# A change to a kernel

A Trainium2 kernel in Tile. Each change is traced through the code before it is run; then its result is given, and at the end why.

## The inputs

From the reference program:

~~~python
D_MODEL = 2048
BATCH = 1
SEQ = 512
DEPTH = 1
GMLP_WIDTH = 1024
GMLP_GROUPS = 8
GMLP_GROUP_DIM = GMLP_WIDTH // GMLP_GROUPS
CHUNK = 128
ATTN_HEADS = 8
HEAD_DIM = 128
ATTN_WIDTH = ATTN_HEADS * HEAD_DIM
Q_LORA_RANK = 512
IDX_HEADS = 16
IDX_HEAD_DIM = 64
IDX_ROPE_DIM = 32
INDEX_TOPK = 256
QUERY_BLOCK = 128
ROPE_THETA = 10000.0
FFN_HIDDEN = -(-8 * D_MODEL // (3 * 256)) * 256
N_MOD = 6
NORM_EPS = 1e-6
COL_UV = 0
COL_QLAT = COL_UV + 2 * GMLP_WIDTH
COL_K = COL_QLAT + Q_LORA_RANK
COL_V = COL_K + ATTN_WIDTH
COL_KIDX = COL_V + ATTN_WIDTH
COL_IDXW = COL_KIDX + IDX_HEAD_DIM
COL_GATE = COL_IDXW + IDX_HEADS
IN_COLS = COL_GATE + 2 * D_MODEL
kernel_name = "hybrid_gmlp_dsa_gated_block"
_drawn_inputs = setup_inputs
def setup_inputs(seed: int = 0) -> dict:
    key = jax.random.key(seed)
    ks = iter(jax.random.split(key, 32))
    f32 = jnp.float32
    def nrm(shape, scale):
        return jax.random.normal(next(ks), shape, f32) * scale
    def gain(shape):
        return 1.0 + 0.1 * jax.random.normal(next(ks), shape, f32)
    L = DEPTH
    return {
        "x": nrm((BATCH, SEQ, D_MODEL), 1.0),
        "c": nrm((BATCH, D_MODEL), 1.0),
        "w_mod": nrm((L, D_MODEL, N_MOD * D_MODEL), 0.5 * D_MODEL ** -0.5),
        "b_mod": nrm((L, N_MOD * D_MODEL), 0.01),
        "g_pre_mix": gain((L, D_MODEL)),
        "g_post_mix": gain((L, D_MODEL)),
        "w_in": nrm((L, D_MODEL, IN_COLS), D_MODEL ** -0.5),
        "gmlp_ln_g": gain((L, GMLP_WIDTH)),
        "gmlp_ln_b": nrm((L, GMLP_WIDTH), 0.02),
        "gmlp_w_s": nrm((L, GMLP_GROUPS, CHUNK, CHUNK), CHUNK ** -0.5),
        "gmlp_b_s": gain((L, GMLP_GROUPS, CHUNK)),
        "q_lat_norm_g": gain((L, Q_LORA_RANK)),
        "w_q_up": nrm((L, Q_LORA_RANK, ATTN_WIDTH), Q_LORA_RANK ** -0.5),
        "w_qidx_up": nrm((L, Q_LORA_RANK, IDX_HEADS * IDX_HEAD_DIM), Q_LORA_RANK ** -0.5),
        "kidx_ln_g": gain((L, IDX_HEAD_DIM)),
        "kidx_ln_b": nrm((L, IDX_HEAD_DIM), 0.02),
        "w_proj_a": nrm((L, GMLP_WIDTH, D_MODEL), GMLP_WIDTH ** -0.5),
        "w_proj_b": nrm((L, ATTN_WIDTH, D_MODEL), ATTN_WIDTH ** -0.5),
        "w_out": nrm((L, D_MODEL, D_MODEL), D_MODEL ** -0.5),
        "g_pre_ffn": gain((L, D_MODEL)),
        "g_post_ffn": gain((L, D_MODEL)),
        "w_ffn_gate": nrm((L, D_MODEL, FFN_HIDDEN), D_MODEL ** -0.5),
        "w_ffn_up": nrm((L, D_MODEL, FFN_HIDDEN), D_MODEL ** -0.5),
        "w_ffn_down": nrm((L, FFN_HIDDEN, D_MODEL), FFN_HIDDEN ** -0.5),
    }
def setup_inputs(seed=0):
    import zlib
    import numpy as np
    out = dict(_drawn_inputs(seed))
    spreads = {}
    factors = {'b_mod': 3.15,
     'gmlp_ln_b': 21.95,
     'q_lat_norm_g': 2.831,
     'kidx_ln_g': 3.442,
     'kidx_ln_b': 8.0,
     'gmlp_ln_g': 2.705}
    for name, (base, spread) in spreads.items():
        noise = np.random.default_rng([zlib.crc32(name.encode()), seed]).standard_normal(out[name].shape)
        drawn = base * np.exp(spread * noise) if base else spread * noise
        out[name] = __import__('jax').numpy.asarray(drawn.astype(out[name].dtype))
    for name, factor in factors.items():
        out[name] = (out[name] * factor).astype(out[name].dtype)
    return out
~~~

## The kernel

This version passes the check below. Parts that the changes do not touch are left out, as marked.

~~~python
from contextlib import ExitStack
import numpy as np
import concourse.bass as bass
import concourse.tile as tile
from concourse import mybir
from concourse.masks import make_identity
F32 = mybir.dt.float32
F32R = mybir.dt.float32r
I32 = mybir.dt.int32
AF = mybir.ActivationFunctionType
ALU = mybir.AluOpType
AX = mybir.AxisListType
P = 128
S = 512
D = 2048
KD = D // P
FF = 5632
KF = FF // P
H = 8
HI = 16
HT = 256
EPS = 1e-6
FILL = -3.3e38
# ... lines 24 to 35 stand in the diff
class Side:
    def __init__(self, name, gen):
        self.name, self.gen, self.hold, self.ready, self.done = name, gen, 0, 0.0, False
        self.kind, self.arg = "ev", 0.0
        self.advance()
    def advance(self):
        try:
            self.kind, self.arg = next(self.gen)
# ... lines 44 to 51 stand in the diff
        ctx.enter_context(tc.manual_schedule())
        body(ctx, tc, nc, a, out)
def body(ctx, tc, nc, a, out):
    PSUM = bass.MemoryType.PSUM
    sy, gq = nc.sync, nc.gpsimd
    def tt(o, x, y, op):
        nc.vector.tensor_tensor(out=o, in0=x, in1=y, op=op)
    def ts(o, x, s1, op0, s2=None, op1=None):
        kw = {} if op1 is None else {"op1": op1}
        nc.vector.tensor_scalar(out=o, in0=x, scalar1=s1, scalar2=s2, op0=op0, **kw)
    def stt(o, x, s, y, op0, op1, **kw):
        nc.vector.scalar_tensor_tensor(out=o, in0=x, scalar=s, in1=y, op0=op0, op1=op1, **kw)
    def act(o, x, f, **kw):
        nc.scalar.activation(o, x, f, **kw)
    def f32(t):
        return t.bitcast(F32)
    def split(src, h, l):
        nc.scalar.copy(h, src)
        tt(l, src, f32(h), ALU.subtract)
    def pool(name, side="left", **kw):
        return tc.alloc_tile_pool(name=name, bufs=1, side=side, **kw)
    const = ctx.enter_context(tc.tile_pool(name="const", bufs=1))
    wp = ctx.enter_context(tc.tile_pool(name="wp", bufs=1))
    pp = ctx.enter_context(tc.tile_pool(name="pp", bufs=1, space=PSUM))
    drp = ctx.enter_context(tc.tile_pool(name="drp", bufs=1, space=bass.MemoryType.DRAM))
    def ps_mm(name="ps"):
        return pp.tile([P, 512], F32, name=name, tag="mm", bufs=4)
    def ps_aux(name="pa"):
        return pp.tile([P, 512], F32, name=name, tag="aux", bufs=4)
    def banks(name):
        return [ps_mm(name) if i < 4 else ps_aux(name) for i in range(8)]
    plan = []
    side = []
    loaded, parts = {}, {}
    now = {"pe": 0.0, "ve": 0.0}
    def start(name, gen):
        side.append(Side(name, gen))
        side[-1].ready = max(now["ve"], now["pe"]) + 1.0
        side.sort(key=lambda s: s.name in ("mods", "index"))
    def drain(*names):
        for s in list(side):
            while s.name in names and not s.done:
                if s.kind == "ev":
                    now["ve"] += s.arg
                if s.kind == "pe":
                    s.hold = s.arg[1] if isinstance(s.arg, tuple) else s.arg
                if s.kind == "wait":
                    for o in side:
                        if o is not s and not o.done:
                            now["ve"] += o.arg if o.kind == "ev" else 0.0
                            o.hold = o.arg[1] if isinstance(o.arg, tuple) else o.hold
# ... lines 103 to 112 stand in the diff
        if not stream and i < len(plan) and i not in loaded:
            fetch(i)
    stream, used = [], {"row": 0}
    def pump():
        while stream:
            what, i = stream[0]
            if what == "w":
                if i >= 3 and i - 3 not in parts:
                    return
                fetch(i)
            else:
                if len(mods.raw) >= used["row"] + 3:
# ... lines 125 to 155 stand in the diff
                while not s.done and s.kind != "pe" and now["ve"] < now["pe"] - EV_SLACK:
                    now["ve"] += s.arg
                    s.ready, s.hold = now["ve"], 0
                    kind = s.kind
                    s.advance()
                    if kind != "ev":
                        break
            st.mm(*parts[i])
            free = 4 - sum(s.hold for s in side)
            for s in list(side):
                least, most = s.arg if s.kind == "pe" and isinstance(s.arg, tuple) else (s.arg, s.arg)
                if not s.done and s.kind == "pe" and least <= free and s.ready <= now["pe"] - PE_SLACK:
                    s.hold = min(free, most)
                    free -= s.hold
                    now["pe"] += 0.5 * s.hold
# ... lines 171 to 177 stand in the diff
        nc.tensor.matmul(ps, wl, xh, start=first, stop=False)
        nc.tensor.matmul(ps, wh, xh, start=False, stop=False)
        nc.tensor.matmul(ps, wh, xl, start=False, stop=last)
    def nat3(ps, xh, xl, wh, wl, first, last):
        nc.tensor.matmul(ps, xl, wh, start=first, stop=False)
        nc.tensor.matmul(ps, xh, wh, start=False, stop=False)
        nc.tensor.matmul(ps, xh, wl, start=False, stop=last)
    ident = const.tile([P, P], F32, name="ident")
    make_identity(nc, ident)
    ones = const.tile([P, P], F32, name="ones")
    nc.vector.memset(ones, 1.0)
    eps = const.tile([P, 1], F32, name="eps")
    nc.vector.memset(eps, EPS)
    vec = const.tile([P, N_VEC], F32, name="vec")
    bmod = const.tile([P, 96], F32, name="bmod")
    macc = const.tile([P, 2, 96], F32, name="macc")
    mod = const.tile([P, 96], F32, name="mod")
# ... lines 195 to 200 stand in the diff
    v_d = drp.tile([H, P, 4, P], F32, name="v_d")
    qi_d = drp.tile([3, 4, P, 512], F32R, name="qi_d")
    x1_d = drp.tile([4, P, D], F32, name="x1_d")
    gg_d = drp.tile([32, P], F32, name="gg_d")
    xpool = pool("xpool")
    Xh = xpool.tile([P, 2, KD, HT], F32R, name="Xh")
    Xl = xpool.tile([P, 2, KD, HT], F32R, name="Xl")
    def two(t):
        return t.rearrange("p (a t) -> p a t", a=2)
    def xm(t, k):
        return t[:, :, k, :]
    def xs(t, k, tok):
        return t[:, tok // 2, k, (tok % 2) * P:(tok % 2) * P + P]
# ... lines 214 to 228 left out
    class Mods:
        def __init__(self, name, side_, queue, bufs):
            self.pool, self.queue, self.bufs = pool(name, side_), queue, bufs
            self.cb = self.pool.tile([P, D], F32, name="cb")
            self.raw = {}
        def load(self, i):
            self.raw[i] = []
            for hf in range(2):
                w = self.pool.tile([P, 1024], F32, name="modw", tag="modw", bufs=self.bufs)
                self.queue.dma_start(w, a["w_mod"][i, :, hf * 1024:(hf + 1) * 1024])
                self.raw[i].append(w)
# ... lines 240 to 242 left out
        def end(self, i):
            stt(mod[:, i:i + 1], macc[:, 0, i:i + 1], macc[:, 1, i:i + 1], bmod[:, i:i + 1], ALU.add, ALU.add)
        def gen(self, rows, cost=2.0):
# ... lines 246 to 264 left out
    def row(i):
# ... lines 266 to 270 left out
    def begin():
# ... lines 272 to 292 left out
        sums = [u[:, 4, :], u[:, 5, :]]
# ... lines 294 to 314 left out
        act(xk(k), xk(k), AF.Identity, bias=mod[:, k:k + 1], scale=gsm[:, k:k + 1])
# ... lines 316 to 328 left out
    cur, E = {}, {}
    def natural8(w, key, ks, first, last, post=None, pre=None):
        for k in ks:
            def mm(h, l, k=k):
                if k == first:
                    cur[key] = banks(key)
                for c in range(2):
                    for t in range(4):
                        nat3(cur[key][c * 4 + t], xs(Xh, k, t), xs(Xl, k, t), h[:, c * 512:(c + 1) * 512],
                             l[:, c * 512:(c + 1) * 512], k == first, k == last)
            plan.append(Step(a[w][k], mm, post=post if k == last else None,
                             pre=(lambda k=k: pre(k)) if pre else None))
    def feats8(w, key, ks, first, last, post=None, pre=None):
        for k in ks:
            def mm(h, l, k=k):
                if k == first:
                    cur[key] = banks(key)
                for m in range(8):
                    mm3(two(cur[key][m]), h[:, m * P:(m + 1) * P], l[:, m * P:(m + 1) * P], xm(Xh, k), xm(Xl, k),
                        k == first, k == last)
            plan.append(Step(a[w][k], mm, post=post if k == last else None,
                             pre=(lambda k=k: pre(k)) if pre else None))
    def natural4(src, key, nk, lhs, toks, done, pre=None):
        for kk in range(nk // 2):
            def mm(h, l, kk=kk):
                if kk == 0:
                    cur[key] = {t: ps_mm(key) for t in toks}
                for j in range(2):
                    k = 2 * kk + j
                    for t in toks:
                        xh, xl = lhs(k, t)
                        nat3(cur[key][t], xh, xl, h[:, j * 512:(j + 1) * 512], l[:, j * 512:(j + 1) * 512],
                             k == 0, k == nk - 1)
# ... lines 362 to 364 left out
    def ftile(src, ng, xh, xl, bank, done, m=P, n=S, pre=None):
        key = {}
        for g in range(ng):
            def mm(h, l, g=g):
                if g == 0:
                    key["ps"] = bank()
                o = two(key["ps"][:m]) if n == S else key["ps"][:m, :n]
                for j in range(8):
                    k = g * 8 + j
                    mm3(o, h[:, j * m:(j + 1) * m], l[:, j * m:(j + 1) * m], xh(k), xl(k), k == 0, k == ng * 8 - 1)
            plan.append(Step(src(g), mm, n=8 * m, dur=5.2 * n / S, pre=pre if g == 0 else None,
                             post=(lambda: done(key["ps"])) if g == ng - 1 else None))
# ... lines 377 to 402 left out
        x1, x2 = src[:, :, 0:half], src[:, :, half:2 * half]
# ... lines 404 to 439 left out
        gw["bs"] = g.tile([P, 8, P], F32, name="bs")
        gw["ws"] = g.tile([P, 8, P], F32, name="ws")
# ... lines 442 to 452 left out
        g, ws = gw["p"], gw["ws"]
# ... lines 454 to 488 left out
        g, bs, ws = gw["p"], gw["bs"], gw["ws"]
# ... lines 490 to 502 left out
                t0 = g.tile([P, P], F32, name="t0", tag="t0", bufs=1)
# ... lines 504 to 522 left out
        ql["raw"] = ql["mg"][:3] + [tp.tile([P, S], F32, name="qraw")]
# ... lines 524 to 551 left out
        ftile(lambda g, m=m: a["w_ql"][m, g], 2, hx, lx, ps_mm, ql_done(m), pre=ql_start if m == 0 else None)
    M = {}
# ... lines 554 to 558 left out
        M["bias"] = [b.tile([P, P * (i + 1)], F32, name=f"bias{i}") for i in range(4)]
        kk = M["kkp"] = pool("kkp", "right")
# ... lines 561 to 576 left out
    def ki_done(ps):
        kiT = ql["tp"].tile([P, S], F32, name="kiT", tag="qsq", bufs=1)[:80]
        nc.scalar.copy(kiT, ps[:80])
        def chain():
            while any(s.name in ("sv", "qln") and not s.done for s in side):
                yield "wait", 0.0
# ... lines 583 to 657 left out
    def rope_heads(dst_d, c, last=False):
# ... lines 659 to 724 left out
    def index():
        def me():
            return [s for s in side if s.name == "index"][0]
        while "ki" not in M:
            yield "wait", 0.0
        bias, tri = M["bias"], M["tri"]
# ... lines 731 to 742 left out
        for c in range(2):
            while f"qi{c}" not in M:
                yield "wait", 0.0
# ... lines 746 to 784 left out
    def chunk(w, c, nk, lhs, toks, done, pre=None):
        natural4(lambda kk: a[w][c, kk], f"{w}{c}", nk, lhs, toks, done, pre)
    G = {}
    def g_start():
        yield "ev", 0.0
        while any(s.name in ("rope", "kt") and not s.done for s in side):
            yield "wait", 0.0
# ... lines 792 to 797 left out
        while "indexed" not in M:
            yield "wait", 0.0
# ... lines 800 to 809 left out
    def attention():
        at = G["atp"] = pool("atp", "right")
        bias = M["bias"]
# ... lines 813 to 835 left out
        for s in range(len(units) + 2):
# ... lines 837 to 858 left out
            if s < len(units):
# ... lines 860 to 868 left out
                for j, (i, o) in enumerate(parts_(pr)):
                    w = P * (i + 1)
                    act(sc[:, o:o + w], sc[:, o:o + w], AF.Exp, bias=mx[:, j:j + 1], scale=1.0,
                        accum_out=sm[:, j:j + 1])
# ... lines 873 to 882 left out
    def gate(w, j, dst, pre=None):
        ftile(lambda g: a[w][j, g], 2, hx, lx, ps_mm, lambda ps: act(dst(), ps, AF.Tanh, scale=0.5), pre=pre)
    def project(w, j, dst, pre=None):
        def done(ps):
# ... lines 887 to 890 left out
        ftile(lambda g: a[w][j], 1, lambda k: two(ya["h"][:, k, :]), lambda k: two(ya["l"][:, k, :]), ps_mm, done,
              pre=pre)
# ... lines 893 to 927 left out
    first = True
    for j in list(range(KD - 5, KD)) + list(range(KD - 5)):
        gate("w_gb", j, gb_of(j), pre=b_start if first else None)
        first = False
        if j < KD - 5:
            project("w_proj_b", j, gb_of(j))
    for j in range(KD - 5, KD):
        project("w_proj_b", j, gb_of(j))
    O = {}
    def o_start():
        drain("merge", "mods")
        G["mods"].pool.release()
        G["g2"].release()
        G["gbp"].release()
        G["gap"].release()
# ... lines 943 to 949 stand in the diff
        O["row"] = p.tile([P, D], F32, name="ggrow")
        def rows():
            yield "pe", 1
            pg = ps_aux("pg")
            nc.tensor.transpose(pg[:32, :P], gg, ident)
            yield "ev", 0.1
            e = p.tile([32, P], F32, name="gge")
            nc.scalar.copy(e, pg[:32, :P])
            gq.dma_start(gg_d, e)
            gq.dma_start(O["row"], gg_d[0:16].rearrange("a b -> (a b)").partition_broadcast(P))
        start("rows", rows())
    def mix_start(hf):
        p = O["p"]
        O["mix", hf] = p.tile([P, 2, D], F32, name="mix", tag="mix", bufs=2)
        O["ssq", hf] = p.tile([P, 2, 4], F32, name="ssq", tag="ssq", bufs=2)
    def x_load(hf, i):
        if i == 0:
            drain("mix")
            O["x", hf] = O["p"].tile([P, 2, D], F32, name="xn", tag="xn", bufs=1)
        t, c = i // 4, (i % 4) * 512
        gq.dma_start(O["x", hf][:, t, c:c + 512], a["x"][hf * 2 + t, :, c:c + 512])
    def mix_done(hf, g):
        mix, ssq = O["mix", hf], O["ssq", hf]
# ... lines 973 to 979 stand in the diff
            start("mix", mix_chain(hf))
    def sum_of(ssq, p):
        s = p.tile([P, 1], F32, name="rc", tag="rc", bufs=4)
        nc.vector.reduce_sum(out=s, in_=ssq, axis=AX.X)
        return s
    def root(s):
        act(s, s, AF.Sqrt, bias=eps[:, 0:1], scale=1.0 / D)
    def inv(s):
        nc.vector.reciprocal(out=s, in_=s)
    def mix_chain(hf):
        p, mix, ssq, xn = O["p"], O["mix", hf], O["ssq", hf], O["x", hf]
# ... lines 991 to 993 left out
        def add(t, c):
            stt(part(mix, t, c), part(mix, t, c), r[t], part(xn, t, c), ALU.mult, ALU.add)
        def square(t, c):
            junk = p.tile([P, 1024], F32, name="junk2", tag="junk2", bufs=1)
# ... lines 998 to 1033 left out
        norm(1)
        yield "next", 0.0
        for kk in range(0, KD, 4):
            yield "pe", 2
            pt = [ps_aux("pt") for _ in range(2)]
            for j in range(4):
                for t in range(2):
                    o = (j % 2) * HT + t * P
                    nc.tensor.transpose(pt[j // 2][:, o:o + P], xn[:, t, (kk + j) * P:(kk + j + 1) * P], ident)
# ... lines 1043 to 1053 stand in the diff
                def mm(h, l, hf=hf, g=g, k=k):
                    if k == 0:
                        O["ps"] = {(t, c): ps_mm("po") for t in range(2) for c in range(2)}
                    for t in range(2):
                        for c in range(2):
                            nat3(O["ps"][t, c], xs(Xh, k, hf * 2 + t), xs(Xl, k, hf * 2 + t),
                                 h[:, c * 512:(c + 1) * 512], l[:, c * 512:(c + 1) * 512], k == 0, k == KD - 1)
                def pre(hf=hf, g=g, k=k):
                    if hf == 0 and g == 0 and k == 0:
                        o_start()
                    if g == 0 and k == 8:
                        mix_start(hf)
                    if g == 1 and 4 <= k < 12:
# ... lines 1067 to 1192 stand in the diff
    return np.cos(ang), np.sin(ang)
def _tiles(w, g=8, m=P):
    K, M = w.shape
    return w.reshape(K // (P * g), g, P, M // m, m).transpose(3, 0, 2, 1, 4).reshape(M // m, K // (P * g), P, g * m)
def _col(v, n):
    return np.asarray(v).reshape(n, P).T
def layout(inp):
    g = {k: np.asarray(v) for k, v in inp.items()}
    w = g["w_in"][0]
# ... lines 1202 to 1211 left out
    o["w_ki"] = _tiles(w[:, 4608:4688], 8, 80)[0]
    o["w_k"] = w[:, 2560:3584].reshape(KD, P, 1024)
    o["w_v"] = _tiles(w[:, 3584:4608], 2, 512)
    o["w_gv"] = w[:, 1024:2048].reshape(KD, P, 1024)
    o["w_u"] = w[:, 0:1024].reshape(KD, P, 1024)
    o["w_ga"] = _tiles(w[:, 4688:6736])
    o["w_gb"] = _tiles(w[:, 6736:8784])
    o["w_q"] = _tiles(g["w_q_up"][0], 2, 512)
    o["w_qi"] = _tiles(g["w_qidx_up"][0], 2, 512)
# ... lines 1221 to 1229 stand in the diff
    o["kidx_ln_b"] = g["kidx_ln_b"][0]
    cq, sq = _rope(S, P)
    ci, si = _rope(S, 32)
    for n, v in (("cosq", cq), ("sinq", sq), ("cosi", ci), ("sini", si)):
        o[n] = v.astype(np.float32).reshape(4, P, -1).transpose(1, 0, 2)
    r = np.arange(P)
    o["tri"] = np.where(r[None, :] <= r[:, None], 0.0, NEG).astype(np.float32)
    o["trw"] = np.where(r[:, None] <= r[None, :], 0.0, 1.0).astype(np.float32)
    return {k: np.ascontiguousarray(v) for k, v in o.items()}
# ... lines 1239 to 1253 left out
~~~

## The check

Each version is built for the chip and then run in the instruction-level simulator with its race detector on. The run must end, and the outputs must be finite and agree with the reference within bounds. A version can fail by a data race, a semaphore race, a deadlock, NaN or inf, wrong values, a read of memory that it has not written, or a refusal by the build. The simulator fills memory that was never written with NaN and refuses most reads of bytes that still belong to an earlier tile. Tile gives a tile its slot at its first write; tiles of one tag take their slots in the order in which the code first writes them, while other ready work may be reordered; a deadlock over slots is found when the kernel is built. The race detector takes semaphore waits and drains, with what follows from them, as order. Queue order serves between TensorE's matmuls and transposes, except in the row-tile case below; on another engine it does not order a compute instruction's write after an earlier compute instruction's read, whatever the distance. It also counts as data races, when nothing orders them, two engines on one PSUM bank and 32-partition quadrant, reads included; two matmuls from different row tiles of one tiling mode into one bank and quadrant; and two Pool instructions in which different Q7 cores both read or both write the same 16 partitions, the cores being counted from each operand's start partition. A wait on an engine's compute instruction covers its earlier compute instructions. Most reads of SBUF or PSUM bytes last written under another tensor's name are refused, padding included.

## Change 1, to the kernel above

~~~diff
--- before.py
+++ after.py
@@ -24,12 +24,10 @@
 MARK = -3.4028e38
 NEG = -1e30
 DMA_AHEAD = 4
-SPLIT_AHEAD = 2
-FILL_UNITS = 5
+UNITS = 11
 KA = 5
 PREP_RATE = 0.6
 MODS_M = 18
-LAST = 4
 EV_SLACK = 0.0
 PE_SLACK = 0.3
 V_GPM, V_GOM, V_GPF, V_GOF, V_QG, V_LG, V_LB, N_VEC = 0, 16, 32, 48, 64, 68, 76, 84
@@ -44,8 +42,9 @@
         except StopIteration:
             self.done = True
 class Step:
-    def __init__(self, src, mm, n=1024, dur=5.2, post=None, pre=None, cost=0.0):
+    def __init__(self, src, mm, n=1024, dur=5.2, post=None, pre=None, cost=0.0, fix=None, late=None, ahead=2, far=None):
         self.src, self.mm, self.n, self.dur, self.post, self.pre, self.cost = src, mm, n, dur, post, pre, cost
+        self.fix, self.late, self.ahead, self.far = fix, late, ahead, far
 def build(tc, a, out):
     nc = tc.nc
     with ExitStack() as ctx:
@@ -103,10 +102,30 @@
                             o.advance()
                 s.advance()
         side[:] = [s for s in side if not s.done]
+    def force(name, until):
+        while not until():
+            for s in [s for s in side if s.name == name]:
+                now["ve"] += s.arg if s.kind == "ev" else 0.0
+                if s.kind == "pe":
+                    s.hold = s.arg[1] if isinstance(s.arg, tuple) else s.arg
+                s.advance()
+        side[:] = [s for s in side if not s.done]
     prepared = {"n": 0, "f": 0.0}
+    more = {"F": 1 << 30, "G": 1 << 30}
     def fetch(i):
-        raw = wp.tile([P, 1024], F32, name="wraw", tag="wraw", bufs=3)
-        sy.dma_start(raw[:, :plan[i].n], plan[i].src)
+        o, g = i - more["F"] - 4, i - more["G"] - 6
+        if g >= 0:
+            o = (more["G"] + 2 - more["F"] + g // 9 * 6 + g % 9 - 3) if g % 9 >= 3 else -1
+        if g >= 0 and g % 9 < 3:
+            raw = more["d"].tile([P, 1024], F32, name="draw", tag="draw", bufs=3)
+        elif o >= 0 and o % 6 < 3:
+            raw = more["p"].tile([P, 1024], F32, name="xraw", tag="xraw", bufs=3)
+        else:
+            raw = wp.tile([P, 1024], F32, name="wraw", tag="wraw", bufs=3)
+        if callable(plan[i].src):
+            plan[i].src(raw)
+        else:
+            sy.dma_start(raw[:, :plan[i].n], plan[i].src)
         loaded[i] = raw
     def load(i):
         pump()
@@ -125,31 +144,49 @@
                     return
                 mods.load(i)
             stream.pop(0)
+    fixed = set()
+    def prefix(i):
+        if i < len(plan) and plan[i].fix and i not in fixed:
+            fixed.add(i)
+            load(i)
+            plan[i].fix(i, loaded[i])
     def divide(i):
         if i < len(plan) and i not in parts:
             while i not in loaded:
                 load(i)
             st, raw = plan[i], loaded[i]
-            p, n = (wp, 3) if i < len(plan) - LAST + 3 else (E["p"], LAST - 3)
+            prefix(i)
+            o, g = i - more["F"] - 2, i - more["G"] - 3
+            if g >= 0:
+                o = more["G"] + 1 - more["F"] + g // 8 * 5 + g % 8 - 3
+            p, n = (more["p"], 2) if o >= 0 and o % 5 < 2 else (wp, 3)
+            if g >= 0 and g % 8 < 3:
+                p, n = more["d"], 3
             h = p.tile([P, 1024], F32R, name="wh", tag="wh", bufs=n)
             l = p.tile([P, 1024], F32R, name="wl", tag="wl", bufs=n)
             split(raw[:, :st.n], h[:, :st.n], l[:, :st.n])
             parts[i] = (h, l)
-    def ahead():
+    def ahead(st):
+        if st.far:
+            return st.far
         return DMA_AHEAD if prepared["n"] == KD else DMA_AHEAD - 1
     def run():
-        post, pcost = None, 0.0
+        post, late, pcost = None, None, 0.0
         for i, st in enumerate(plan):
             if post:
                 post()
                 now["ve"] = max(now["ve"], now["pe"]) + pcost
             if st.pre:
                 st.pre()
-            for j in range(i, i + SPLIT_AHEAD + 1):
+            for j in range(i, i + st.ahead + 1):
+                if st.far:
+                    prefix(j + 2)
                 load(j)
                 divide(j)
-            for j in range(i + SPLIT_AHEAD + 1, i + ahead() + 1):
+            for j in range(i + st.ahead + 1, i + ahead(st) + 1):
                 load(j)
+            if late:
+                late()
             now["ve"] = max(now["ve"], now["pe"]) + 1.2
             now["pe"] += st.dur
             for s in list(side):
@@ -171,7 +208,7 @@
                     s.ready = 0.0
                     s.advance()
             side[:] = [s for s in side if not s.done]
-            post, pcost = st.post, st.cost
+            post, late, pcost = st.post, st.late, st.cost
         if post:
             post()
     def mm3(ps, wh, wl, xh, xl, first, last):
@@ -195,6 +232,7 @@
     gsm = const.tile([P, KD], F32, name="gsm")
     gsf = const.tile([P, KD], F32, name="gsf")
     gg = const.tile([P, 32], F32, name="gg")
+    const.tile([P, 64], F32, name="cpad")
     q_d = drp.tile([H, P, S], F32, name="q_d")
     k_d = drp.tile([H, P, S], F32, name="k_d")
     kn_d = drp.tile([8, P, 512], F32, name="kn_d")
@@ -943,7 +981,11 @@
         ql["g0"].release()
         ya["p"].release()
         O["p"] = p = pool("op")
-        O["fp"] = [pool("fp0", "right")]
+        r = O["rp"] = pool("rp", "right")
+        O["hn"] = [r.tile([P, 512], F32, name=f"hn{t}") for t in range(4)]
+        r.tile([P, 120], F32, name="rpad")
+        O["hp"] = pool("h2p", "right")
+        O["h2"] = O["hp"].tile([P, 2, KD, HT], F32, name="h2f")
         stt(gg[:, 0:16], mod[:, 32:48], 0.5, vec[:, V_GOM:V_GOM + 16], ALU.mult, ALU.mult)
         tt(gg[:, 16:32], mod[:, 80:96], vec[:, V_GOF:V_GOF + 16], ALU.mult)
         stt(gsf, mod[:, 64:80], 1.0, vec[:, V_GPF:V_GPF + 16], ALU.add, ALU.mult)
@@ -973,7 +1015,7 @@
         for t in range(2):
             for c in range(2):
                 ps, o = O["ps"][t, c], g * 1024 + c * 512
-                junk = O["p"].tile([P, 512], F32, name="junk", tag="junk", bufs=2)
+                junk = O["p"].tile([P, 512], F32, name="junk", tag="junk", bufs=1)
                 act(junk, ps, AF.Square, scale=0.5, accum_out=ssq[:, t, g * 2 + c:g * 2 + c + 1])
                 tt(mix[:, t, o:o + 512], ps, O["row"][:, o:o + 512], ALU.mult)
         if g == 1:
@@ -1043,11 +1085,27 @@
             for j in range(4):
                 yield "ev", 0.4
                 k = kk + j
-                h2 = p.tile([P, HT], F32, name="h2", tag="h2", bufs=2)
+                h2 = O["h2"][:, hf, k, :]
                 act(h2, pt[j // 2][:, (j % 2) * HT:(j % 2) * HT + HT], AF.Identity, bias=mod[:, 48 + k:49 + k],
                     scale=gsf[:, k:k + 1])
                 nc.scalar.copy(Xh[:, hf, k, :], h2)
                 tt(Xl[:, hf, k, :], h2, f32(Xh[:, hf, k, :]), ALU.subtract)
+                O["ready"] = hf, k
+            if hf and kk >= 8:
+                for n in range(4):
+                    yield "ev", 1.2
+                    h2_sum(kk - 8, n)
+    def h2_sum(k, n):
+        a11, a21 = [O["h2"][:, hf, k:k + 4, :] for hf in range(2)]
+        a12, a22 = [O["h2"][:, hf, k + 8:k + 12, :] for hf in range(2)]
+        if n == 0:
+            tt(a22, a22, a21, ALU.subtract)
+        elif n == 1:
+            tt(a21, a11, a21, ALU.subtract)
+        elif n == 2:
+            stt(a11, a22, -1.0, a11, ALU.mult, ALU.subtract)
+        else:
+            stt(a12, a11, -1.0, a12, ALU.mult, ALU.subtract)
     for hf in range(2):
         for g in range(2):
             for k in range(KD):
@@ -1067,126 +1125,346 @@
                         x_load(hf, k - 4)
                 plan.append(Step(a["w_out"][g, k], mm, dur=2.6, pre=pre,
                                  post=(lambda hf=hf, g=g: mix_done(hf, g)) if k == KD - 1 else None))
-    hid = {}
-    def hid_of(j):
-        if j not in hid:
-            hid[j] = O["fp"][-1].tile([P, S], F32, name=f"hid{j}")
-        return hid[j]
-    def unit(j, hf, pre=None):
-        n, o = (S, 0) if hf is None else (HT, hf * HT)
-        sg = {}
-        def gate_done(ps):
-            sg[0] = O["fp"][0].tile([P, S], F32, name="sg", tag="sg", bufs=2)
-            act(sg[0][:, :n], ps[:, :n], AF.Silu)
-        def up_done(ps):
-            tt(hid_of(j)[:, o:o + n], sg[0][:, :n], ps[:, :n], ALU.mult)
-        xh = hx if hf is None else lambda k: Xh[:, hf, k, :]
-        xl = lx if hf is None else lambda k: Xl[:, hf, k, :]
-        ftile(lambda g: a["w_ffn_gate"][j, g], 2, xh, xl, ps_mm, gate_done, n=n, pre=pre)
-        ftile(lambda g: a["w_ffn_up"][j, g], 2, xh, xl, ps_mm, up_done, n=n)
-    def f_start():
+    sa_d = [drp.tile([P, 4, HT], F32, name=f"sa_d{p}") for p in range(KF // 2)]
+    sb_d = [drp.tile([P, 3, HT], F32, name=f"sb_d{p}") for p in range(KF // 2)]
+    t2_d = [[drp.tile([P, 1024], F32, name=f"t2_d{i}{m}") for m in range(KF // 4)] for i in range(2)]
+    B = {}
+    def hn_of(u, t):
+        return O["hn"][t] if t < 2 or u % 2 == 0 else O["hn1"][t - 2]
+    def fill(hf):
+        for k in range(KD):
+            def mm(h, l, k=k):
+                if k == 0:
+                    B["f"] = {(t, c): ps_mm("fl") for c in range(2) for t in range(2)}
+                if hf:
+                    B["fk"] = k
+                for c in range(2):
+                    for t in range(2):
+                        nat3(B["f"][t, c], xs(Xh, k, hf * 2 + t), xs(Xl, k, hf * 2 + t), h[:, c * 512:(c + 1) * 512],
+                             l[:, c * 512:(c + 1) * 512], k == 0, k == KD - 1)
+            def pre(k=k):
+                if hf:
+                    force("mix", lambda: O["ready"] >= (1, k))
+            def post():
+                for t in range(2):
+                    hn = hn_of(0, hf * 2 + t)
+                    act(hn, B["f"][t, 0], AF.Silu)
+                    tt(hn, hn, B["f"][t, 1], ALU.mult)
+            def src(raw, k=k):
+                for c in range(2):
+                    i = (k // 8 + c) % 2
+                    sy.dma_start(raw[:, c * 512:(c + 1) * 512], a["w_gu"][0, i, k % 8][:, c * 512:(c + 1) * 512])
+            plan.append(Step(src, mm, dur=2.7, pre=pre, post=post if k == KD - 1 else None))
+    def s_chain():
+        while any(s.name == "mix" and not s.done for s in side):
+            yield "wait", 0.0
+        O["p"].release()
+        p = O["sp"] = pool("sp")
+        h2 = O["h2"]
+        for n in (1, 2, 4):
+            O[f"s{n}"] = [p.tile([P, 8, HT], F32R, name=f"s{n}{x}") for x in "hl"]
+        for n, hf, k0 in ((1, 1, 8), (2, 0, 0), (3, 1, 0), (4, 0, 8)):
+            while n == 3 and B.get("fk", -1) < 7:
+                yield "wait", 0.0
+            for i in range(0, 8, 4):
+                yield "ev", 1.2
+                h, l = (Xh[:, 1], Xl[:, 1]) if n == 3 else O[f"s{n}"]
+                split(h2[:, hf, k0 + i:k0 + i + 4, :], h[:, i:i + 4, :], l[:, i:i + 4, :])
+        B["sums"] = True
+    def sums_end():
         drain("mix")
-        O["p"].release()
-        O["fp"].append(pool("fp1", "right"))
-    for j in range(FILL_UNITS):
-        unit(j, 0)
-    for j in range(FILL_UNITS):
-        unit(j, 1, f_start if j == 0 else None)
-    for j in range(FILL_UNITS, KF):
-        unit(j, None, (lambda: d_split(0)) if j == KF - 1 else None)
+        force("sums", lambda: "sums" in B)
+        O["hp"].release()
+        p = O["xp"] = more["p"] = pool("xp", "right")
+        O["u2"] = [p.tile([P, 512], F32, name=f"u2{t}") for t in range(2)]
+        O["hn1"] = [p.tile([P, 512], F32, name=f"hn1{t}") for t in range(2)]
+        b = banks("st")
+        B.update(A=b[0:2], D=b[2:4], B=b[4:6], C=b[6:8])
+    def tok(x, k, t):
+        return x[:, k, t * P:(t + 1) * P]
+    def product(bank, xh, xl, k, h, l, c, first, last):
+        for t in range(2):
+            ws = slice(c * 512, c * 512 + 512)
+            for x, w in ((xl, h), (xh, h), (xh, l)):
+                st = first and x is xl
+                nc.tensor.matmul(bank[t], tok(x, k, t), w[:, ws], start=st, stop=last and w is l,
+                                 skip_group_check=True)
+    def strassen(u):
+        kw = dict(dur=2.7, ahead=3, far=6)
+        w = a["w_gu"][u]
+        for k in range(8):
+            def src1(raw, k=k):
+                sy.dma_start(raw, w[0, k])
+            def fix1(i, raw, k=k):
+                load(i + 1)
+                z = loaded[i + 1]
+                tt(z.rearrange("p (c n) -> p c n", c=2), raw.rearrange("p (c n) -> p c n", c=2),
+                   z[:, None, 512:].to_broadcast([P, 2, 512]), ALU.add)
+                tt(raw[:, 512:], z[:, :512], raw[:, 512:], ALU.add)
+                gq.dma_start(t2_d[u % 2][k // 2][:, (k % 2) * 512:(k % 2) * 512 + 512], raw[:, 512:])
+            def mm1(h, l, k=k):
+                product(B["A"], Xh[:, 0], Xl[:, 0], k, h, l, 0, k == 0, k == 7)
+                product(B["B"], *O["s2"], k, h, l, 1, k == 0, k == 7)
+            def post1():
+                for t in range(2):
+                    nc.scalar.copy(O["u2"][t], B["A"][t])
+            def late1():
+                for t in range(2):
+                    tt(O["u2"][t], B["B"][t], O["u2"][t], ALU.add)
+            def src2(raw, k=k):
+                sy.dma_start(raw[:, 512:], w[1, k][:, 512:])
+            def mm2(h, l, k=k):
+                product(B["D"], *O["s1"], k, h, l, 0, k == 0, k == 7)
+                product(B["C"], Xh[:, 1], Xl[:, 1], k, h, l, 1, k == 0, k == 7)
+            def post2():
+                for t in range(2):
+                    hn = hn_of(u, 2 + t)
+                    tt(hn, B["D"][t], O["u2"][t], ALU.add)
+                    nc.scalar.copy(B["D"][t], hn)
+            def late2():
+                for t in range(2):
+                    hn = hn_of(u, 2 + t)
+                    tt(hn, B["C"][t], hn, ALU.add)
+                for t in range(2):
+                    tt(B["C"][t], B["C"][t], O["u2"][t], ALU.add)
+            end = k == 7
+            plan.append(Step(src1, mm1, fix=fix1, post=post1 if end else None, late=late1 if end else None,
+                             pre=sums_end if u == 1 and k == 0 else None, **kw))
+            plan.append(Step(src2, mm2, post=post2 if end else None, late=late2 if end else None, **kw))
+        for m in range(4):
+            end = m == 3
+            def pair(raw, i, c, m=m):
+                sy.dma_start(raw.rearrange("p (k n) -> p k n", k=2),
+                             w[i, 2 * m:2 * m + 2, :, c * 512:(c + 1) * 512].rearrange("k p n -> p k n"))
+            def mm3_(h, l, m=m):
+                for j in range(2):
+                    product(B["A"], Xh[:, 0, 8:], Xl[:, 0, 8:], 2 * m + j, h, l, j, False, m == 3 and j == 1)
+            def post3():
+                for t in range(2):
+                    act(hn_of(u, t), B["A"][t], AF.Silu)
+            def mm4(h, l, m=m):
+                for j in range(2):
+                    product(B["D"], *O["s4"], 2 * m + j, h, l, j, False, m == 3 and j == 1)
+            def post4():
+                for t in range(2):
+                    stt(hn_of(u, t), hn_of(u, t), -1.0, B["D"][t], ALU.mult, ALU.mult)
+            def src5(raw, m=m):
+                sy.dma_start(raw, t2_d[u % 2][m])
+            def fix5(i, raw):
+                tt(raw, raw, loaded[i - 2], ALU.add)
+            def mm5(h, l, m=m):
+                for j in range(2):
+                    product(B["C"], Xh[:, 1, 8:], Xl[:, 1, 8:], 2 * m + j, h, l, j, False, m == 3 and j == 1)
+                if m < 2:
+                    hid_out(u - 1, m, B["B"])
+            def post5():
+                for t in range(2):
+                    act(O["u2"][t], B["C"][t], AF.Silu)
+            def late5():
+                for t in range(2):
+                    stt(hn_of(u, 2 + t), O["u2"][t], -1.0, hn_of(u, 2 + t), ALU.mult, ALU.mult)
+            plan.append(Step(lambda raw, pair=pair: pair(raw, 1, 0), mm3_, post=post3 if end else None, **kw))
+            plan.append(Step(lambda raw, pair=pair: pair(raw, 0, 1), mm4, late=post4 if end else None, **kw))
+            def late6(m=m):
+                hid_sums(u - 1, m, B["B"])
+            plan.append(Step(src5, mm5, fix=fix5, post=post5 if end else None,
+                             late=late5 if end else late6 if m < 2 else None, **kw))
+    fill(0)
+    plan[-1].late = lambda: start("sums", s_chain())
+    fill(1)
+    more["F"] = len(plan)
+    for un in range(1, UNITS):
+        strassen(un)
+    def hid_out(u, i, bs):
+        for j, b in zip((i, i + 2), bs):
+            for t in range(4):
+                nc.tensor.transpose(b[:, t * P:(t + 1) * P], hn_of(u, t)[:, j * P:(j + 1) * P], ident)
+    def hid_sums(u, i, bs):
+        p = O["xp"]
+        sa = p.tile([P, 4, HT], F32, name="sa", tag="sa", bufs=2)
+        sb = p.tile([P, 3, HT], F32, name="sb", tag="sb", bufs=1)
+        nc.scalar.copy(sb[:, 0:2, :], two(bs[1]))
+        nc.scalar.copy(sa[:, 0, :], bs[0][:, :HT])
+        tt(sa[:, 2, :], sb[:, 1, :], bs[0][:, HT:], ALU.subtract)
+        tt(sa[:, 3, :], sa[:, 0, :], bs[0][:, HT:], ALU.subtract)
+        stt(sa[:, 1, :], sa[:, 2, :], -1.0, sa[:, 0, :], ALU.mult, ALU.subtract)
+        stt(sb[:, 2, :], sa[:, 1, :], -1.0, sb[:, 0, :], ALU.mult, ALU.subtract)
+        gq.dma_start(sa_d[u * 2 + i], sa)
+        gq.dma_start(sb_d[u * 2 + i], sb)
     def d_start():
+        O["sp"].release()
         xpool.release()
         p = E["p"] = pool("dp")
+        more["d"] = p
+        for n in ("wh", "wl"):
+            p.tile([P, 1024], F32R, name=n, tag=n, bufs=3)
         E["row"] = p.tile([P, D], F32, name="frow")
         gq.dma_start(E["row"], gg_d[16:32].rearrange("a b -> (a b)").partition_broadcast(P))
-        E["f"] = p.tile([P, 4, 1024], F32, name="fo")
+        E["f"] = p.tile([P, 4, D], F32, name="fo")
+        E["x1"] = p.tile([P, 4, D], F32, name="x1")
         E["ssq"] = p.tile([P, 4, 4], F32, name="fssq")
         E["sum"] = p.tile([P, 4], F32, name="fsum")
-    def d_split(k):
-        p, n = (E["p"], LAST) if "p" in E else (O["fp"][1], 1)
-        hh = p.tile([P, S], F32R, name="hh", tag="hh", bufs=n)
-        hl = p.tile([P, S], F32R, name="hl", tag="hl", bufs=n)
-        split(hid[k], hh, hl)
-        E[k] = hh, hl
-    def f_of(t, g, c):
-        return E["f"][:, t, c * 512:(c + 1) * 512] if g == 0 else hid[t * 2 + c]
-    def x1_of(t, c):
-        return hid[8 + t * 4 + c]
-    def d_square(t, g, c):
-        junk = E["p"].tile([P, 512], F32, name="junk", tag="junk", bufs=2)
-        act(junk, E["ps"][t, c], AF.Square, accum_out=E["ssq"][:, t, g * 2 + c:g * 2 + c + 1])
-    def d_scale(t, g, c):
-        o = g * 1024 + c * 512
-        tt(f_of(t, g, c), E["ps"][t, c], E["row"][:, o:o + 512], ALU.mult)
-    def d_evac(t, g, c):
-        d_square(t, g, c)
-        d_scale(t, g, c)
-    def d_mm(t, c, k, h, l):
-        hh, hl = E[k]
-        nat3(E["ps"][t, c], hh[:, t * P:(t + 1) * P], hl[:, t * P:(t + 1) * P], h[:, c * 512:(c + 1) * 512],
-             l[:, c * 512:(c + 1) * 512], k == 0, k == KF - 1)
+        nc.vector.memset(E["ssq"], 0.0)
+    def f_of(t, c):
+        return E["f"][:, t, c * 512:(c + 1) * 512]
+    def d_square(t, c, x):
+        junk = E["p"].tile([P, 512], F32, name="junk", tag="junk", bufs=1)
+        act(junk, x, AF.Square, accum_out=E["ssq"][:, t, c:c + 1])
+    def d_scale(t, c, x, s):
+        stt(f_of(t, c), x, s, E["row"][:, c * 512:(c + 1) * 512], ALU.mult, ALU.mult)
     def d_add(t, c, r):
-        f, o = f_of(t, c // 2, c % 2), c * 512
-        stt(f, f, r, x1_of(t, c), ALU.mult, ALU.add)
-        sy.dma_start(out[t][:, o:o + 512], f)
-    def d_end(t):
-        d_square(t, 1, 1)
+        f = f_of(t, c)
+        stt(f, f, r, E["x1"][:, t, c * 512:(c + 1) * 512], ALU.mult, ALU.add)
+        sy.dma_start(out[t][:, c * 512:(c + 1) * 512], f)
+    def d_end(t, c, x, s):
+        d_square(t, c, x)
         r = E["p"].tile([P, 1], F32, name="rd", tag="rd", bufs=4)
-        act(r, E["ssq"][:, t, 3:4], AF.Sqrt, bias=E["sum"][:, t:t + 1], scale=1.0 / D)
-        for late in E.pop("late", ()):
-            d_add(*late)
+        act(r, E["ssq"][:, t, c:c + 1], AF.Sqrt, bias=E["sum"][:, t:t + 1], scale=1.0 / D)
+        d_scale(t, c, x, s)
         inv(r)
-        for c in range(3):
-            d_add(t, c, r)
-        d_scale(t, 1, 1)
-        if t == 3:
-            d_add(t, 3, r)
-        E["late"] = [(t, 3, r)]
+        for i in range(4):
+            d_add(t, i, r)
     def d_sum(t):
         s = E["sum"][:, t:t + 1]
-        nc.vector.reduce_sum(out=s, in_=E["ssq"][:, t, 0:3], axis=AX.X)
+        nc.vector.reduce_sum(out=s, in_=E["ssq"][:, t, :], axis=AX.X)
         ts(s, s, 1.0 / D, ALU.mult, EPS, ALU.add)
-    for g in range(2):
-        for k in range(KF):
-            def mm(h, l, g=g, k=k):
-                if k == 0:
-                    b = banks("dn")
-                    E["ps"] = {(t, c): b[t * 2 + c] for t in range(4) for c in range(2)}
-                if g == 0 or k < KF - LAST:
-                    for t in range(4):
-                        for c in range(2):
-                            d_mm(t, c, k, h, l)
+    def quarter(bank, x, i, h, l, c, first, last):
+        xh, xl = x
+        ws = slice(c * 512, c * 512 + 512)
+        for t in range(2):
+            xs_ = slice(i * HT + t * P, i * HT + t * P + P)
+            for n, (y, w) in enumerate(((xl, h), (xh, h), (xh, l))):
+                nc.tensor.matmul(bank[t], y[:, xs_], w[:, ws], start=first and n == 0, stop=last and n == 2,
+                                 skip_group_check=True)
+    def down(v):
+        kw = dict(dur=2.7, ahead=3, far=6)
+        w = a["w_dn"][v]
+        NP = KF // 2
+        for p in range(NP):
+            def keep(h, l, p=p):
+                E["a", p] = h, l
+            def srca(raw, p=p):
+                sy.dma_start(raw, sa_d[p].rearrange("p a t -> p (a t)"))
+            def src1(raw, p=p):
+                sy.dma_start(raw, w[0, p])
+            def fix1(i, raw, p=p):
+                load(i + 1)
+                z = loaded[i + 1]
+                tt(z.rearrange("p (c n) -> p c n", c=2), raw.rearrange("p (c n) -> p c n", c=2),
+                   z[:, None, 512:].to_broadcast([P, 2, 512]), ALU.add)
+                tt(raw[:, 512:], z[:, :512], raw[:, 512:], ALU.add)
+                gq.dma_start(t2_d[v % 2][p // 2][:, (p % 2) * 512:(p % 2) * 512 + 512], raw[:, 512:])
+            def mm1(h, l, p=p):
+                quarter(B["A"], E["a", p], 0, h, l, 0, p == 0, p == NP - 1)
+                if v == 0 and p < 2:
+                    E["x", p] = h, l
+                else:
+                    quarter(B["B"], E["a", p], 1, h, l, 1, p == 0, p == NP - 1)
+            def post1():
+                for t in range(2):
+                    nc.scalar.copy(O["u2"][t], B["A"][t])
+            def late1():
+                for t in range(2):
+                    tt(O["u2"][t], B["B"][t], O["u2"][t], ALU.add)
+            def src2(raw, p=p):
+                sy.dma_start(raw[:, 512:], w[1, p][:, 512:])
+            def mm2(h, l, p=p):
+                quarter(B["D"], E["a", p], 2, h, l, 0, p == 0, p == NP - 1)
+                if v == 0 and p == 0:
+                    E["z"] = h, l
+                    hid_out(UNITS - 1, 0, B["B"])
+                    hid_out(UNITS - 1, 1, B["C"])
                     return
-                E["w", k] = h, l
-                for t in range(4 if k == KF - 1 else 0):
-                    ks = range(KF - LAST, KF)
-                    for c, kk in [(c, kk) for c in range(2) for kk in ks] if t else [(c, kk) for kk in ks for c in range(2)]:
-                        d_mm(t, c, kk, *E["w", kk])
-                    d_evac(t, 1, 0)
-                    d_sum(t)
-                    d_end(t)
-            def pre(g=g, k=k):
-                if g == 0 and k == 0:
-                    d_start()
-                    d_split(1)
-                if k + 2 < KF:
-                    d_split(k + 2)
-                elif g == 0:
-                    d_split(k + 2 - KF)
-                if g == 1 and k in range(26, 30):
+                if v == 0 and p == 1:
+                    for q, (zh, zl) in enumerate((E["z"], (h, l))):
+                        quarter(B["B"], E["a", q], 1, *E["x", q], 1, q == 0, False)
+                        quarter(B["C"], E["a", q], 3, zh, zl, 1, q == 0, False)
+                    return
+                quarter(B["C"], E["a", p], 3, h, l, 1, p == 0, p == NP - 1)
+            def post2():
+                for t in range(2):
+                    hn = O["hn1"][t]
+                    tt(hn, B["D"][t], O["u2"][t], ALU.add)
+                    nc.scalar.copy(B["D"][t], hn)
+            def late2():
+                for t in range(2):
+                    hn = O["hn1"][t]
+                    tt(hn, B["C"][t], hn, ALU.add)
+                for t in range(2):
+                    tt(B["C"][t], B["C"][t], O["u2"][t], ALU.add)
+            def hid_last():
+                for i in range(2):
+                    hid_sums(UNITS - 1, i, B["BC"[i]])
+            end = p == NP - 1
+            plan.append(Step(srca, keep, pre=d_start if v == p == 0 else None, **{**kw, "dur": 0.0}))
+            plan.append(Step(src1, mm1, fix=fix1, post=post1 if end else None, late=late1 if end else None, **kw))
+            plan.append(Step(src2, mm2, post=post2 if end else hid_last if v == p == 0 else None,
+                             late=late2 if end else None, **({**kw, "ahead": 2} if v == 0 and p == 1 else kw)))
+        for m in range(NP // 2):
+            end = m == NP // 2 - 1
+            def pair(raw, i, c, m=m):
+                sy.dma_start(raw.rearrange("p (k n) -> p k n", k=2),
+                             w[i, 2 * m:2 * m + 2, :, c * 512:(c + 1) * 512].rearrange("k p n -> p k n"))
+            def mm3_(h, l, m=m, end=end):
+                for j in range(2):
+                    quarter(B["A"], E["a", 2 * m + j], 0, h, l, j, False, end and j == 1)
+            def mm4(h, l, m=m, end=end):
+                for j in range(2):
+                    quarter(B["D"], E["a", 2 * m + j], 2, h, l, j, False, end and j == 1)
+            def src5(raw, m=m):
+                sy.dma_start(raw, t2_d[v % 2][m])
+            def fix5(i, raw):
+                tt(raw, raw, loaded[i - 2], ALU.add)
+            def mm5(h, l, m=m, end=end):
+                for j in range(2):
+                    quarter(B["C"], E["a", 2 * m + j], 1, h, l, j, False, end and j == 1)
+            def late_v22():
+                for t in range(2):
+                    d_square(2 + t, 2 + v, O["hn1"][t])
+                    d_scale(2 + t, 2 + v, O["hn1"][t], -1.0)
+                for t in range(4 if v else 0):
                     for c in range(4):
-                        gq.dma_start(x1_of(k - 26, c), x1_d[k - 26][:, c * 512:(c + 1) * 512])
-            def post(g=g):
-                for t in range(4):
-                    for c in range(2):
-                        d_evac(t, 0, c)
-            plan.append(Step(a["w_ffn_down"][g, k], mm, pre=pre, post=post if g == 0 and k == KF - 1 else None))
+                        gq.dma_start(E["x1"][:, t, c * 512:(c + 1) * 512], x1_d[t][:, c * 512:(c + 1) * 512])
+            def out_of(bank, t0, c, s):
+                for t in range(2):
+                    d_square(t0 + t, c, B[bank][t])
+                    d_scale(t0 + t, c, B[bank][t], s)
+            def late_a():
+                out_of("A", 0, v, 1.0)
+                if v:
+                    for t in range(2):
+                        d_sum(t)
+                        d_sum(2 + t)
+            def late_d():
+                if v == 0:
+                    out_of("D", 0, 2, -1.0)
+                else:
+                    for t in range(2):
+                        d_end(t, 3, B["D"][t], -1.0)
+            def post_c():
+                if v == 0:
+                    out_of("C", 2, 0, 1.0)
+                else:
+                    for t in range(2):
+                        d_end(2 + t, 1, B["C"][t], 1.0)
+            for j in range(2):
+                def keep(h, l, p=2 * m + j):
+                    E["a", p] = h, l
+                def srcb(raw, p=2 * m + j):
+                    sy.dma_start(raw[:, :3 * HT], sb_d[p].rearrange("p a t -> p (a t)"))
+                plan.append(Step(srcb, keep, n=3 * HT, **{**kw, "dur": 0.0}))
+            plan.append(Step(lambda raw, pair=pair: pair(raw, 1, 0), mm3_, late=late_a if end else None, **kw))
+            plan.append(Step(lambda raw, pair=pair: pair(raw, 0, 1), mm4, late=late_d if end else None, **kw))
+            plan.append(Step(src5, mm5, fix=fix5, post=post_c if end else None, late=late_v22 if m == 1 else None, **kw))
+    more["G"] = len(plan)
+    for v in range(2):
+        down(v)
     begin()
     prep_by(1)
     run()
     E["p"].release()
-    O["fp"][1].release()
-    O["fp"][0].release()
+    O["xp"].release()
+    O["rp"].release()
 def _rope(seq, dim):
     inv = (np.float32(1.0) / (np.float32(10000.0) ** (np.arange(0, dim, 2, dtype=np.float32) / np.float32(dim))))
     ang = np.arange(seq, dtype=np.float32)[:, None] * inv.astype(np.float32)[None, :]
@@ -1221,9 +1499,11 @@
     o["w_proj_a"] = _tiles(g["w_proj_a"][0])[:, 0]
     o["w_proj_b"] = _tiles(g["w_proj_b"][0])[:, 0]
     o["w_out"] = g["w_out"][0].reshape(KD, P, 2, 1024).transpose(2, 0, 1, 3)
-    o["w_ffn_gate"] = _tiles(g["w_ffn_gate"][0])
-    o["w_ffn_up"] = _tiles(g["w_ffn_up"][0])
-    o["w_ffn_down"] = g["w_ffn_down"][0].reshape(KF, P, 2, 1024).transpose(2, 0, 1, 3)
+    wg, wu = [g[n][0].reshape(2, 8, P, UNITS, 512).transpose(0, 3, 1, 2, 4) for n in ("w_ffn_gate", "w_ffn_up")]
+    o["w_gu"] = np.stack([np.concatenate([wg[0], wu[1]], axis=-1), np.concatenate([wg[1], wu[0]], axis=-1)], axis=1)
+    wd = g["w_ffn_down"][0].reshape(UNITS, 2, 2, P, 2, 2, 512).transpose(1, 4, 5, 0, 2, 3, 6).reshape(2, 2, 2, KF // 2, P, 512)
+    o["w_dn"] = np.stack([np.concatenate([wd[0, 0], wd[1, 1]], axis=-1),
+                          np.concatenate([wd[1, 0], wd[0, 1]], axis=-1)], axis=1)
     o["gmlp_b_s"] = g["gmlp_b_s"][0]
     o["gmlp_w_s"] = g["gmlp_w_s"][0].transpose(2, 0, 1)
     o["kidx_ln_g"] = g["kidx_ln_g"][0]
~~~

### Trace

1. The hunks, in order.
- Constants: `UNITS = 11` replaces `SPLIT_AHEAD`, `FILL_UNITS` and `LAST`.
- `Step` gains `fix`, `late`, `ahead`, `far`.
- `force` is new; `fetch` spreads raw tiles over tags `wraw`, `xraw`, `draw` (3 slots each).
- `prefix` and `divide`: `wh`/`wl` come from `wp` (3), `xp` (2), `dp` (3); `run` calls `late` after the next step's loads.
- `cpad`: an unwritten 64-column tile.
- `o_start`: pools `rp` (`hn0..3`) and `h2p` (`h2f`, [P,2,16,256]).
- `junk` drops to one slot.
- `mix_chain` writes `h2f`; `h2_sum` forms token-side sums in place.
- The FFN becomes `fill`, `strassen`, `down`, with eight fixed PSUM banks A, D, B, C and DRAM scratch `sa_d`, `sb_d`, `t2_d`.
- `layout`: `w_gu`, `w_dn`.

2. Layout. `wg` has shape [khalf, unit, 8, P, 512]; `np.stack(axis=1)` gives [unit, i, k, P, 1024]. With B11=wg0, B21=wg1, B12=wu0, B22=wu1: `w[0]`=[B11|B22], `w[1]`=[B21|B12]. In `fill`'s `src`, k=0,c=0 takes i=0 left (wg0); c=1 takes i=1 right (wu0); k=8,c=0 takes i=1 left (wg1); c=1 takes i=0 right (wu1). All four agree.

3. `h2_sum` algebra. n=0: a22←A22−A21. n=1: a21←A11−A21. n=2: a11←−(A22−A21)−A11 = A21−A22−A11 = S. n=3: a12←−S−A12. `s_chain` maps s1=(hf1,k8)=A22−A21, s2=(hf0,k0)=S, s3=(hf1,k0)=A11−A21 into `Xh[:,1,0:8]`, s4=(hf0,k8)=−S−A12. Are the inputs written? The call at kk=8 reads k 0..3 and 8..11, at kk=12 k 4..7 and 12..15; each follows its `act(h2, ...)` and the `Xh`/`Xl` copies. Nothing is read early.

4. `fix1`. `src2` loads only `raw[:, 512:]`=B12; is the unwritten left half of `z` read? The first `tt` reads `raw` and `z[:, None, 512:]`, and writes z=[B11+B12 | B22+B12]. The left half is written there, before the second `tt` reads `z[:, :512]`: raw right = B11+B12+B22 = T, stored to `t2_d`. The in-place right half is a hazard only if overwritten before use: c=0 writes the left, c=1 reads and writes the same element. `run` calls `prefix(j + 2)` ahead of `divide`, and `divide(i)` fixes step i before i+1 is split; so the split of `z` sees all 1024 columns written.

5. Products. A=A11B11; B=S·T; u2=A+B; D=(A22−A21)(B11+B12); C=(A11−A21)(B22+B12). Phase two adds A12B21 to A: gate for tokens half 0. D+u2 is written back, then s4·`pair(0,1)`=B22 is added. Coefficients: D+u2 = A11B11 + (A22−A21)(B11+B12) + (A21−A22−A11)(B11+B12+B22) = −A11B12 + S·B22. Adding (−S−A12)B22 gives −(A11B12+A12B22) = −up; `post4` has the −1. `hn`=D+u2+C = −A11B12 + (A21−A22−A11)B22 + A11B22 + A11B12 − A21B22 − A21B12 = −A22B22 − A21B12 = −up; `late5` has the −1. C+u2 = A11B11 + S·T + (A11−A21)(B22+B12) = A21B11 − A22·T. Phase two adds A22·(T + `loaded[i-2]`=B21): A21B11 + A22B21. That is the gate, sign positive.

6. Seeded accumulation. `nc.scalar.copy(B["D"][t], hn)` and the `tt` into `B["C"]` write PSUM, then matmuls continue with `start=False`. The Trainium skill, "PSUM — Partial Sum Buffer", states that engine writes leave the written-bits alone and that a matmul without the first flag adds where the bit is set. All 512 columns of D and C were matmul-written after their last `start=True`, and no other start touches those banks in `strassen`. The adds land on the seed. The writes are fp32 from ScalarE and VectorE, and every new `tt` has at most one PSUM input.

7. Order of post and late. For k=7: mm1, then at step mm2: post1, late1, mm2; at the next step post2, late2, `mm3_`. A is read by post1 before `mm3_` accumulates. At m=3: post3 (Silu into hn 0,1), then `post4` as late of mm4, post5, late5. Do hn0/hn1 still hold unit u−1 when `hid_out(u-1, m)` runs at m=0,1? post3 of u comes at m=3, later. Tokens 2,3 alternate `hn`/`hn1` by parity: post2 of u writes `hn_of(u)`, `hid_out` reads `hn_of(u-1)`. For u=10 that is `hn[2..3]`; `down` uses `hn1` only as scratch. Transposes into B follow late1; `late6` reads B before the next `hid_out`.

8. `fix5` reads `loaded[i - 2]`: is its raw slot still its own? The code holds the tile, so the question is slot cycles. `far=6` loads i..i+6, seven raws; tags give 6 slots in `strassen`, rotated three and three. Raw i+6 reuses the tag slot of raw i, already split three steps back; when fix5(i+5) is issued it reads raw i+3, whose slot is reused by raw i+9, issued later. No inverted order. Splits: i..i+3 live against 5 slots. In `down`, `keep` parts live two to four further steps: step i+3 divides while i−4 is live, 8 against 8 slots; part i+3 reuses that of i−5. For v=0: G0 (a0), G1, G2 are kept until G5; dividing G8 reuses G0's slot. G5 carries `ahead: 2`, so G8 is divided at G6, after G5's matmuls. By `divide`: G3..5 go to `dp`, G6.. by o%5; F=16 fill offsets aside, G−F=10·28=280, G6 has o=281, G7 282 (`wp`). Before G3, o=step−F−2: G0 278, G1 279 (`wp`), G2 280 (`xp`), G6 `xp`, G7 `wp` (third slot), G8 `wp` (G0's). This matches.

9. `srca` for p reads `sa_d[p]`. Unit 9's sums are written during unit 10; unit 10's (p=20,21) by `hid_last` after G2. Read p=20 is far later. p=0 was written in unit 1. In v=0,p=0, `hid_out` uses B and C before their deferred groups start at G5 with `q == 0` as first. `t2_d[v%2]`: indices p//2 ≤ 10 of 11; each half is written before `src5` is loaded, the last fix1 (p=21, two steps from the phase end) being prefixed five steps ahead, `src5(m)` needing only its m. In `strassen`, `src5(3)` is far after k=7.

10. Pool timing. `more["p"]` is set in `sums_end`, pre of step F. At F−1 (`ahead` 2, far None) loads reach F+3, o=−1; divides reach F+1, o=−1. `more["d"]`: at G−1 loads reach G+5 (g=−1), divides G+2 (g=−1). Both boundaries close exactly. `divide(F)` at F−2 triggers `fix1`; F+1 was already loaded at step F−3, reusing F−2's slot, already split.

11. `d_start` releases `sp` and `xpool` at G; mm5 of unit 10 was issued. It calls `p.tile` for `wh`, `wl` without writing; slots come at first write, so these hold nothing.

12. `ssq`. For tokens 0,1: columns 0, 2 (v=0), 1 (late_a) precede `d_sum`; column 3 is still the memset zero, added in `d_end`. Tokens 2,3: 2, 0, 3 precede; column 1 is zero. `hid_sums` gives sa=[A11, S, A22−A21, A11−A21] with sb=[A12,A22,s4]: sa2=A22−A21, sa1=−sa2−A11=S, sb2=−S−A12. Phase two: `mm3_` index 0 (A12), mm4 index 2, mm5 index 1 (A22). Consistent with step 5.

13. Correction to step 5. The term to cancel is −A22·T, but phase two adds +A22·(T+B21): sum A21B11 − A22T + A22T + A22B21. Rechecking C+u2: A11B11 − A11T + A11(B22+B12) = 0; A21T − A21(B22+B12) = A21B11; −A22T remains. The result stands.

14. Space. In `down`: `dp` holds wh/wl 24, draw 12, frow 8, fo 32, x1 32, junk 2 = 110 KiB; `wp` 36; `xp` 12+16+8+11 = 47; `rp` 8.5; about 202 KiB plus `const` near 4, against about 208. Bytes: 206336 + 480 + const (512·2+336+384·2+768+128·2+256 ≈ 3400) ≈ 210300 of about 212,800. It fits narrowly.

15. Forecast. No fault certain from the printed lines. The riskiest access is accumulation onto engine-written D and C, closed by the earlier full-bank matmuls under `start=st`. Residual risks: space, unwritten tiles at release, precision of the sums. The version is expected to pass.

Verdict before the run: it passes the check (chance of passing: 66 in 100).

### Result

The version passed the check. It also gave the right result on a Trainium2 chip.

## Why change 1 passed

A near version read memory that it had not written, or went out of bounds:

~~~text
RuntimeError: Attempt to read data for sbuf tensor fssq_16705 (id: 2435) accessed memory that's potentially conflicting with
  - s4h_10642 (line 1166, 
~~~

From that version to this one:

~~~diff
--- before.py
+++ after.py
@@ -29,5 +29,4 @@
 PREP_RATE = 0.6
 MODS_M = 18
-LAST = 4
 EV_SLACK = 0.0
 PE_SLACK = 0.3
@@ -1306,4 +1305,5 @@
         E["ssq"] = p.tile([P, 4, 4], F32, name="fssq")
         E["sum"] = p.tile([P, 4], F32, name="fsum")
+        nc.vector.memset(E["ssq"], 0.0)
     def f_of(t, c):
         return E["f"][:, t, c * 512:(c + 1) * 512]
@@ -1325,7 +1325,6 @@
         for i in range(4):
             d_add(t, i, r)
-    def d_sum(t, c):
+    def d_sum(t):
         s = E["sum"][:, t:t + 1]
-        ts(E["ssq"][:, t, c:c + 1], E["ssq"][:, t, c:c + 1], 0.0, ALU.mult)
         nc.vector.reduce_sum(out=s, in_=E["ssq"][:, t, :], axis=AX.X)
         ts(s, s, 1.0 / D, ALU.mult, EPS, ALU.add)
@@ -1435,6 +1434,6 @@
                 if v:
                     for t in range(2):
-                        d_sum(t, 3)
-                        d_sum(2 + t, 1)
+                        d_sum(t)
+                        d_sum(2 + t)
             def late_d():
                 if v == 0:
~~~

The tightest spot is `d_sum`: `reduce_sum(out=s, in_=E["ssq"][:, t, :])` reads all four columns of `fssq` when `d_square` has written only three. For tokens 0,1 these are columns 0, 2, 1, and column 3 waits for `d_end`. For tokens 2,3 they are 2, 0, 3, and column 1 waits.

`d_start` creates `fssq` in pool `dp` just after `O["sp"].release()`, and `sp` held `s4h`. `nc.vector.memset(E["ssq"], 0.0)` writes every byte under the name `fssq` before any read. The missing column therefore adds zero, and `d_end` adds it later through `bias=E["sum"]`.

The near version had no memset. It cleared the column with `ts(E["ssq"][:, t, c:c + 1], E["ssq"][:, t, c:c + 1], 0.0, ALU.mult)`, which reads its operand before writing it. The message names `fssq_16705` against `s4h_10642` but no instruction. The read is likely that `ts` in the first call, `d_sum(t, 3)` with t=0.

The deciding rule is the check's, and the message shows it: most reads of bytes last written under another tensor's name are refused, this one among them. The `reduce_sum` over all four columns stands in both versions; here the memset protects it. No chip run of the near version is shown.

The trace in hindsight. The forecast was right. Step 12 decided it ("column 3 is still the memset zero"), though step 15 ranked the seeded PSUM accumulation riskier.

False steps:
- Step 8, "F=16": `more["F"] = len(plan)`, and the two fills alone add 32 steps.
- Step 14, "206336 + 480": 110+36+47+8 KiB is 205824 bytes, plus 480 for `rpad`, which was counted twice.

Step 11 rested on a guess about unwritten tiles at release. The build settles space and those tiles; the simulator pass settles precision for these inputs. The chip run confirms accumulation onto engine-written D and C.

To carry over. When a reduction reads a whole statistics tile before its last column is produced, check that a pure write such as a memset covers that column first. Multiplying the column by 0.0 in place is still a read, and in a pool opened after a release those bytes can belong to the earlier tile.
